# A change to a kernel

A Trainium2 kernel in raw Bass. Each change is traced through the code before it is run; then its result is given, and at the end why.

## The inputs

From the reference program:

~~~python
D_MODEL = 1024
BATCH = 1
SEQ = 128
DEPTH = 2
DEC_BATCH = 1
DEC_SEQ = 512
PAST_LEN = 128
GRID_W = 64
POS_BASE = 10000.0
N_EVEN = (DEPTH + 1) // 2
N_ODD = DEPTH // 2
N_DIR = 2
A_HEADS = 12
A_HEAD_DIM = 64
D_A = A_HEADS * A_HEAD_DIM
DECAY_LORA = 64
AAA_LORA = 64
GATE_LORA = 128
B_GROUPS = 4
B_GROUP_DIM = 64
D_B = B_GROUPS * B_GROUP_DIM
D_C = 512
CONV_WIDTH = 31
D_HEADS = 4
D_HEAD_DIM = 128
D_D = D_HEADS * D_HEAD_DIM
CHUNK = 128
N_EXPERTS = 16
D_EXPERT = 1024
EC_FACTOR = 2
RMS_EPS = 1e-6
LN_EPS = 1e-5
GN_EPS = 64e-5
kernel_name = 'hybrid_rwkv7_fnet_conformer_gmlp_ec_moe_diffusion_step'
~~~

The reference program's inputs, by name, type and shape:

~~~text
x_prompt: float32 [1, 128, 1024]
x_sample: float32 [1, 512, 1024]
state_wkv: float32 [1, 1, 2, 12, 64, 64]
c: float32 [1, 1024]
c_ctx: float32 [1024]
mod_w: float32 [2, 1024, 6144]
mod_b: float32 [2, 6144]
norm_mix: float32 [2, 1024]
norm_ffn: float32 [2, 1024]
final_norm: float32 [1024]
ev_w_in: float32 [1, 1024, 2560]
ev_w_out: float32 [1, 1024, 1024]
ev_mu_rkv: float32 [1, 3, 768]
ev_mu_wag: float32 [1, 3, 1024]
ev_w0: float32 [1, 2, 768]
ev_w1: float32 [1, 2, 1024, 64]
ev_w2: float32 [1, 2, 64, 768]
ev_a0: float32 [1, 2, 768]
ev_a1: float32 [1, 2, 1024, 64]
ev_a2: float32 [1, 2, 64, 768]
ev_g1: float32 [1, 1024, 128]
ev_g2: float32 [1, 128, 768]
ev_k_k: float32 [1, 768]
ev_k_a: float32 [1, 768]
ev_r_k: float32 [1, 12, 64]
ev_gn_w: float32 [1, 768]
ev_gn_b: float32 [1, 768]
od_w_in: float32 [1, 1024, 2048]
od_w_out: float32 [1, 1024, 1024]
od_conv_w: float32 [1, 31, 512]
od_conv_b: float32 [1, 512]
od_cln_g: float32 [1, 512]
od_cln_b: float32 [1, 512]
od_vln_g: float32 [1, 512]
od_vln_b: float32 [1, 512]
od_w_s: float32 [1, 4, 128, 128]
od_b_s: float32 [1, 4, 128]
moe_router: float32 [2, 1024, 16]
moe_router_b: float32 [2, 16]
moe_w_gate: float32 [2, 16, 1024, 1024]
moe_w_up: float32 [2, 16, 1024, 1024]
moe_w_down: float32 [2, 16, 1024, 1024]
~~~

## The kernel

This version passes the check below. Parts that the changes do not touch are left out, as marked.

~~~python
from contextlib import ExitStack, contextmanager
import numpy as np
import concourse.bass as bass
from concourse import mybir
ALU = mybir.AluOpType
ACT = mybir.ActivationFunctionType
AX = mybir.AxisListType
F32 = mybir.dt.float32
F32R = mybir.dt.float32r
U8 = mybir.dt.uint8
U32 = mybir.dt.uint32
P = 128
# ... lines 13 to 16 left out
NT = T // P
# ... lines 18 to 20 left out
HD = 64
# ... lines 22 to 37 left out
for _name, _w in (("ident", 128), ("headones", 128), ("rsel", E + 1), ("dft64", 256), ("posrow", 32), ("poscol", 256), ("tri", 1024), ("eye64", 64), ("sel", 20)):
    CST[_name] = (_n, _n + _w)
    _n += _w
NCST = _n
NKEEP = CST["rsel"][1]
HPV = dict(mu=0, w0=3, a0=5, k_k=7, k_a=8, r_k=9, gn_w=10, gn_b=11)
NHPV = 12
def bcast(ap, axis, n):
    ap = ap.unsqueeze(axis)
    shape = list(ap.shape)
    shape[axis] = n
    return ap.broadcast_to(shape)
def build(nc, t):
    ctx = ExitStack()
    with ctx:
# ... lines 53 to 56 left out
        def sem(name):
            if name.startswith(("slab", "act_done", "dve_done", "pool_done", "sp_done", "pe_done", "swdma")):
                if name not in lasting:
                    lasting[name] = ctx.enter_context(nc.semaphore(name))
                return lasting[name]
            if name not in passing:
                passing[name] = scope[-1].enter_context(nc.semaphore(name))
            return passing[name]
# ... lines 65 to 85 left out
        ps = ctx.enter_context(nc.psum_tensor("ps", [P, 8, 512], F32))
# ... lines 87 to 105 left out
        def routing_weights():
            tables = work["tables"]
            at = NCST - NKEEP - KC * 64 - 32
            return tables[:, at:at + KC * 64].rearrange("p (c r e) -> p c r e", c=KC, r=2), tables[:, at + KC * 64:]
# ... lines 110 to 117 left out
        def fold_router(dve, l):
# ... lines 119 to 124 left out
            for r in range(2):
                dve.tensor_tensor(wg[:, :, r, 0:E], wr, bcast(gain[:, 2 * l + 1, :, r], 2, E), ALU.mult).then_inc(dve_done, 1)
                dve.tensor_tensor(parts[:, r], wr.rearrange("p c e -> p e c"), bcast(mod[:, l, 3, :, r], 1, E), ALU.mult).then_inc(dve_done, 1)
# ... lines 128 to 132 left out
        def keep_route_bias(dve):
# ... lines 134 to 136 left out
            dve.tensor_tensor(route_bias[:, 0:ST], bcast(got[:, 0], 1, ST), bcast(br, 1, ST), ALU.add).then_inc(dve_done, 1)
# ... lines 138 to 141 left out
        def make_diag(pool, l):
            pool.wait_ge(sem("router_read"), 1).then_inc(sem("router_read"), -1)
            for r in range(2):
                pool.tensor_tensor(diag[:, r], bcast(ident, 1, KC), bcast(gain[:, 2 * l + 1, :, r], 2, P), ALU.mult).then_inc(pool_done, 1)
# ... lines 146 to 200 left out
        class Carve:
            def __init__(self, at=0):
                self.at = at
                self.area, self.size = work["area"], work["size"]
            def __call__(self, *shape, parts=P):
                n = int(np.prod(shape))
                ap = self.area[0:parts, self.at:self.at + n]
                self.at += n
                assert self.at <= self.size, self.at
# ... lines 210 to 217 left out
        act_done, dve_done, pool_done, sp_done = (sem(e + "_done") for e in ("act", "dve", "pool", "sp"))
        @contextmanager
        def mixer_memory(layer):
            with ExitStack() as mem:
# ... lines 222 to 224 left out
                m8 = mem.enter_context(nc.sbuf_tensor(f"m8_{layer}", [P, LEVELS, 2, 2 * HD], U8))
# ... lines 226 to 237 left out
        def expert_memory(layer):
            with ExitStack() as mem:
                def tile(name, shape, dt=F32):
                    work[name] = mem.enter_context(nc.sbuf_tensor(f"{name}_{layer}", shape, dt))
# ... lines 242 to 264 left out
        def spread_rates(pe):
            pe.wait_ge(sem("rate_ready"), 1).then_inc(sem("rate_ready"), -1)
            for tt in range(NT):
                last = pe.matmul(pair(0)[:, tt * P:(tt + 1) * P], bcast(tokstat[:, 1, tt], 1, P), ident, start=True, stop=True)
# ... lines 269 to 317 left out
        PAIR0 = (NT * 2 * 2 * 4 * P + NT * 2 * 2 * 2 * HD + NT * 2 * 2 * HD, NT * 2 * 2 * 4 * P + NT * 2 * 2 * 2 * HD + NT * 2 * 2 * HD + KC * 3 * P + 2 * P)
# ... lines 319 to 352 left out
        def mod_turn(pe, parts, bank=6):
# ... lines 354 to 361 left out
        def take_mods(dve, a, b, bank=6):
# ... lines 363 to 366 left out
            for i in range(b - a):
                dve.tensor_tensor(out[:, i], got[:, i], bcast(bias[:, i], 2, 2), ALU.add).then_inc(dve_done, 1)
# ... lines 369 to 371 left out
        def take_gain(dve, l, n):
            part, g = ((1, "norm_mix"), (4, "norm_ffn"))[n]
            dve.scalar_tensor_tensor(gain[:, 2 * l + n], mod[:, l, part], 1.0,
                                        bcast(V(g, 8 * l, 8 * l + 8), 2, 2), ALU.add, ALU.mult).then_inc(dve_done, 1)
            dve.wait_ge(dve_done, 1).then_inc(dve_done, -1)
        def opening():
# ... lines 378 to 392 left out
            m32 = spare[:, D + 2 * T:D + 2 * T + LEVELS * 4 * HD]
# ... lines 394 to 396 left out
            with stage() as block:
# ... lines 398 to 423 left out
                def _(pool):
# ... lines 425 to 435 left out
                    for c in range(KC):
                        g = x[:, c, 0:NS].rearrange("p (r w) -> p r w", w=64)
                        pos = bcast(row[:, c], 2, 64) if c < 4 else bcast(col[:, c - 4], 1, 8)
# ... lines 439 to 512 left out
                    def done(*names):
                        act.wait_ge(act_done, 1).then_inc(act_done, -1)
                        for name in names:
                            act.sem_inc(sem(name), 1)
# ... lines 517 to 546 left out
                    def done(n=1):
                        dve.wait_ge(dve_done, n).then_inc(dve_done, -n)
# ... lines 549 to 583 left out
                        dve.tensor_tensor(h[:, c, NS:T], x[:, c, NS:T], pair(0)[:, NS:T], ALU.mult).then_inc(sem("scaled_d"), 1)
                        if c:
                            prompt(c - 1)
                    prompt(KC - 1)
                    for c in range(KC):
                        mixed(c)
                    dve.wait_ge(sem("half_sigmoid"), 1).then_inc(sem("half_sigmoid"), -1)
                    dve.tensor_scalar(lora[:, 2], lora[:, 2], 0.5, 0.5, ALU.mult, ALU.add).then_inc(dve_done, 1)
                    done()
        def out_weights():
            late = Carve()(3, KC, 256)
            return [Carve(PAIR0[0])(KC, 256)] + [late[:, q] for q in range(3)]
        def load_out(sp, q, w):
            sp.dma_start(out_weights()[q], w[:, q * 256:(q + 1) * 256].rearrange("(c p) n -> p c n", p=P)).then_inc(sem(f"slab{q}"), 16)
        OUT_AT = (3, 2, 0, 1, 2, 0, 1, 2)
        def out_chunk(pe, m, c, first, last):
            mix = work["mix"]
            for a, b in ((0, NS), (NS, T)):
                mm = pe.matmul(pair(OUT_AT[m])[:, a:b], out_weights()[m // 2][:, c, m % 2 * P:(m % 2 + 1) * P], mix[:, (c + 1) % HP if c < HP else c, a:b], start=first, stop=last)
            return mm
        EARLY_OUT = [c for c in range(KC) if c != HP - 1]
        def even_heads():
            mix, lora, wk = work["mix"], work["lora"], work["area"]
            ca = Carve()
            mat = ca(NT, 2, 2, 4, P)
            xx = ca(NT, 2, 2, 2, HD)
            yw = ca(NT, 2, 2, HD)
            us = Carve(ca.at - NT * 4 * HD)(2, NT, P)
            assert ca.at == PAIR0[0]
            win = ca(KC, 3, P)
            w2 = ca(2, P)
            wg = ca(P)
            hpv = ca(NHPV)
            hv = ca(NHPV + 5)
            gnv = ca(2)
            ar = ca(2, NT, 2, P)
            nb = ca(2, NT, P)
            kp = ca(2, NT, P)
            tokm = ca(NT, 4, P)
            vtok = ca(NT, P)
            s0 = ca(2, NT, P)
            rs = ca(4, P)
            bon = ca(T)
            lw0 = ca(T)
            rel = ca(2, NT, P + 1)
            eP = ca(2, NT, P + 1)
            eN = rel
            ec = ca(2, NT)
            ctr = ca(NT)
            stin = ca(2, HD)
            sout = ca(2, HD)
            stmp = ca(2, P)
            ecc = ca(2, NT)
            proj, shf, rkv, kk = x[:, 0:2], x[:, 2:4], x[:, 4:7], x[:, 7]
            lw = (lw0, kk)
            icl = (proj[:, 0], shf[:, 0])
            ysb, yc, ysq, root, gate = proj[:, 0], proj[:, 1], lw0, rkv[:, 1], shf[:, 1]
            place = (1, 0, 1)
            headones = C("headones")
            eye64 = C("eye64")
            tri = C("tri").rearrange("p (z n) -> p z n", z=2)
            lv = work["m8"]
            invT = lambda g, z, hh, lo, hi: xx[lo:hi, g, z, 0, hh]
            inv = lambda g, z, hh, lo, hi: xx[lo:hi, g, 1 - z, 1, hh]
# ... lines 648 to 653 stand in the diff
            usf = us.rearrange("p z t n -> p (z t) n")
            halves = ((0, NS), (NS, T))
            Q, K, VV = 0, 1, 2
# ... lines 657 to 662 stand in the diff
                def _(sp):
                    wv, w2v = wqkv, wlow
                    stv = t["state"].rearrange("z q p v -> q p z v")
                    outv = t["st_out"].rearrange("z q p v -> q p z v")
                    def load_vectors(i):
                        sp.dma_start(hpv, t["hpv"][bass.ds(i, 1)].rearrange("a p n -> p (a n)")).then_inc(sem("hpv_in"), 16)
                    def load_weights(i):
                        for s in (K, Q, VV):
                            sp.dma_start(win[:, :, s], wv[bass.ds(i, 1), s].rearrange("a p c n -> p (a c) n")).then_inc(sem("win_in"), 16)
                        sp.dma_start(w2, w2v[bass.ds(i, 1), :, 0:2].rearrange("a p s n -> p (a s) n")).then_inc(sem("win_in"), 16)
                    def load_gate(i):
                        sp.dma_start(wg, w2v[bass.ds(i, 1), :, 2].rearrange("a p n -> p (a n)")).then_inc(sem("wg_in"), 16)
                    def load_state(i):
                        sp.dma_start(stin, stv[bass.ds(i, 1)].rearrange("a p z v -> p (a z) v")).then_inc(sem("state_in"), 16)
                    load_vectors(0)
                    load_state(0)
                    load_gate(0)
                    for n in range(HERE + BESIDE + RING, 2 * PARTS):
                        load_mods(sp, n)
                    sp.wait_ge(sem("slab_free"), RING).then_inc(sem("slab_free"), -RING)
                    sp.sem_inc(sem("invT_free"), 1)
                    sp.sem_inc(sem("sout_free"), 1)
                    with sp.Fori(0, HP - 1) as i:
                        sp.wait_ge(sem("hpv_free"), 1).then_inc(sem("hpv_free"), -1)
                        load_vectors(i + 1)
                        sp.wait_ge(sem("win_free"), 1).then_inc(sem("win_free"), -1)
                        load_weights(i + 1)
                        sp.wait_ge(sem("state_free"), 1).then_inc(sem("state_free"), -1)
                        load_state(i + 1)
                        sp.wait_ge(sem("sout_ready"), 1).then_inc(sem("sout_ready"), -1)
                        sp.dma_start(outv[bass.ds(i, 1)].rearrange("a p z v -> p (a z) v"), sout).then_inc(sem("state_out"), 16)
                        sp.wait_ge(sem("state_out"), 16).then_inc(sem("state_out"), -16)
                        sp.sem_inc(sem("sout_free"), 1)
                        sp.wait_ge(sem("wg_free"), 1).then_inc(sem("wg_free"), -1)
                        load_gate(i + 1)
                    sp.wait_ge(sem("hpv_free"), 1).then_inc(sem("hpv_free"), -1)
                    sp.wait_ge(sem("win_free"), 1).then_inc(sem("win_free"), -1)
                    load_out(sp, 0, t["ev_w_out"])
                    sp.wait_ge(sem("state_free"), 1).then_inc(sem("state_free"), -1)
                    sp.wait_ge(sem("sout_ready"), 1).then_inc(sem("sout_ready"), -1)
                    sp.dma_start(outv[HP - 1], sout).then_inc(sem("state_out"), 16)
                    sp.wait_ge(sem("mat_free"), 1).then_inc(sem("mat_free"), -1)
                    for q in range(1, 4):
                        load_out(sp, q, t["ev_w_out"])
                    sp.wait_ge(sem("wg_free"), 1).then_inc(sem("wg_free"), -1)
                    sp.wait_ge(sem("state_out"), 16).then_inc(sem("state_out"), -16)
                @block.tensor
                def _(pe):
                    HALF = ((0, HD), (HD, P))
                    def slot_read(n=1):
                        pe.wait_ge(sem("e_read"), n).then_inc(sem("e_read"), -n)
                    def project(s, q, chunks):
                        for c in chunks:
                            for a, b in halves:
                                last = pe.matmul(pair(q)[:, a:b], win[:, c, s], h[:, c, a:b], start=c == 0, stop=c == KC - 1)
                        if chunks[-1] == KC - 1:
                            last.then_inc(sem("e_ready"), 1)
                    def low_ranks(s, places):
                        for a, b in halves:
                            for z, q in enumerate(places):
                                last = pe.matmul(pair(q)[:, a:b], w2[z * HD:z * HD + HD, s], lora[z * HD:z * HD + HD, s, a:b], start=True, stop=True)
                                if b == T:
                                    last.then_inc(sem("e_ready"), 1)
                    def knorm(q):
# ... lines 727 to 742 left out
                        5: (lambda: slot_read(), lambda: knorm(1), lambda: project(Q, 0, (6, 7))),
                        6: (lambda: slot_read(2), lambda: project(VV, 0, (0, 1))),
                        7: (lambda: project(VV, 0, (2, 3)),),
                        8: (lambda: project(VV, 0, (4, 5)),),
                        9: (lambda: project(VV, 0, (6,)),),
                        10: (lambda: project(VV, 0, (7,)),),
                    }
                    def ahead(n):
                        for piece in FILL.get(n, ()):
                            piece()
                    def y_variance():
                        pe.wait_ge(sem("ysq_ready"), 1).then_inc(sem("ysq_ready"), -1)
                        for a, b in halves:
                            last = pe.matmul(pair(1)[:, a:b], headones, ysq[:, a:b], start=True, stop=True)
                        last.then_inc(sem("yvar_ready"), 1)
                    def old_state(j, bank):
                        pe.wait_ge(sem("s0_ready"), 1).then_inc(sem("s0_ready"), -1)
                        for q, (z, tt) in enumerate(steps[j]):
                            pe.matmul(ps[:, bank, q * P:(q + 1) * P], ar[:, z, tt, 0], s0[:, z, tt], start=True, stop=False)
                            for hh in range(2):
                                lo, hi = hh * HD, hh * HD + HD
                                last = pe.matmul(ps[:, bank, q * P + lo:q * P + hi], mat[:, tt, z, hh, 2], vtok[:, tt, lo:hi], start=False, stop=hh == 1)
                        last.then_inc(sem("r_ready"), 1)
                    def heads(following):
                        n = 0
                        for tt in range(NT):
                            if tt in QUERY_ENDS[:-1]:
                                pe.wait_ge(sem("feat_ready"), 1).then_inc(sem("feat_ready"), -1)
                            for z in range(2):
                                if n == 2:
                                    pe.wait_ge(sem("ymean_read"), 1).then_inc(sem("ymean_read"), -1)
                                if n >= 4:
                                    pe.wait_ge(sem("mat_read"), 2).then_inc(sem("mat_read"), -2)
                                for k, src in enumerate((nb, kp)):
                                    for hh in range(2):
                                        lo, hi = hh * HD, hh * HD + HD
                                        last = pe.matmul(ps[:, 4 + (n + 2 + hh) % 4, k * 256:(k + 1) * 256], src[lo:hi, z, tt], ar[lo:hi, z, tt], start=True, stop=True)
                                last.then_inc(sem("mat_ready"), 2)
                                n += 2
                            if tt == 0:
                                pe.wait_ge(sem("gate_read"), 1).then_inc(sem("gate_read"), -1)
                            if tt >= 2:
                                pe.wait_ge(sem("tok_copied"), 1).then_inc(sem("tok_copied"), -1)
                            for z in range(2):
                                pe.transpose(ps[:, tt % 2, z * P:(z + 1) * P], nb[:, z, tt], ident)
                                last = pe.transpose(ps[:, tt % 2, (2 + z) * P:(3 + z) * P], kp[:, z, tt], ident)
                            last.then_inc(sem("tok_ready"), 1)
                            if tt == 0:
                                bonus()
                            if tt == 3:
                                pe.wait_ge(sem("bonus_read"), 1).then_inc(sem("bonus_read"), -1)
                                for k in range(NT):
                                    last = pe.transpose(pair(1)[:, k * P:(k + 1) * P], rkv[:, VV, k * P:(k + 1) * P], ident)
                                last.then_inc(sem("vtok_ready"), 1)
                        pe.wait_ge(sem("vtok_copied"), 1).then_inc(sem("vtok_copied"), -1)
                        y_variance()
                        pe.wait_ge(sem("mat_read"), 4).then_inc(sem("mat_read"), -4)
                        pe.sem_inc(sem("mat_masked"), 1)
                        pe.wait_ge(sem("tok_copied"), 2).then_inc(sem("tok_copied"), -2)
                        old_state(0, 1)
                        seen = {"x_new": 0, "yw_copied": 0}
                        def upto(name, n):
                            if n > seen[name]:
# ... lines 806 to 835 stand in the diff
                                    for k, (lo, hi) in enumerate(HALF):
                                        to, te = HALF[1 - k]
                                        at = (z * 2 + hh) * HD
                                        last = pe.matmul(ps[to:te, 2 + u % 2, at:at + HD], mat[lo:hi, g, z, hh, 0, lo:hi], inv(g, z, hh, lo, hi), start=True, stop=True)
# ... lines 840 to 846 stand in the diff
                                    to, te = HALF[1 - z]
                                    last = pe.matmul(ps[lo:hi, 2 + u % 2, hh * HD:(hh + 1) * HD], mat[lo:hi, g, z, hh, 0, to:te], inv(g, z, hh, lo, hi), start=True, stop=True)
                            last.then_inc(sem("yw_ready"), 1)
                        def corner(g):
                            upto("yw_copied", NZ - NT + g + 1)
                            first, end, bank = CORNERS[g >= CORNERS[1][0]]
                            for hh in range(2):
                                for z, (lo, hi) in enumerate(HALF):
                                    at = (g - first) * P + hh * HD
                                    last = pe.matmul(ps[lo:hi, bank, at:at + HD], yw[lo:hi, g, 0, hh], invT(g, z, hh, lo, hi), start=True, stop=True)
                            if g == end - 1:
                                last.then_inc(sem("corner_ready"), 1)
                        for q in range(NZ + 2):
                            if q < NZ:
                                correct(q)
                            if 0 <= q - 2 < NZ - NT:
                                middle(q - 2)
                            elif q >= 2:
                                corner_middle(q - 2)
                            if q == NZ:
                                if following:
                                    slot_read()
                                corner(0)
                                corner(1)
                            if q == 1:
                                pe.wait_ge(sem("yvar_read"), 1).then_inc(sem("yvar_read"), -1)
                            if q == 2:
                                pe.wait_ge(sem("r_copied"), 1).then_inc(sem("r_copied"), -1)
                            if following and q == 2:
                                take_weights()
                            if following and q % 3 == 2 and q < 3 * KC:
                                project(K, 0, (q // 3,))
                        corner(2)
                        corner(3)
                        corner(4)
                        if following:
                            low_ranks(0, (2, 1))
                        else:
                            keep_busy(pe, 5, 8)
                        pe.wait_ge(sem("corner_copied"), 2).then_inc(sem("corner_copied"), -2)
                        pe.wait_ge(sem("blocks_copied"), 1).then_inc(sem("blocks_copied"), -1)
                        for j, cells in enumerate(steps):
                            if j:
                                old_state(j, 6)
                                if following:
                                    ahead(3 * j)
                                pe.wait_ge(sem("r_copied"), 1).then_inc(sem("r_copied"), -1)
                            for q, (z, tt) in enumerate(cells):
                                for hh in range(2):
                                    lo, hi = hh * HD, hh * HD + HD
                                    last = pe.matmul(ps[:, 7, q * P + lo:q * P + hi], mat[:, tt, z, hh, 0], rs[:, q, lo:hi], start=True, stop=True)
                            last.then_inc(sem("u_ready"), 1)
                            if following:
                                ahead(3 * j + 1)
                            if not following:
                                keep_busy(pe, 5, 3)
                            pe.wait_ge(sem("u_copied"), 1).then_inc(sem("u_copied"), -1)
                            if j == ST - 1:
                                break
                            if j == 1:
                                pe.wait_ge(sem("s_read"), 1).then_inc(sem("s_read"), -1)
                            for q, (z, tt) in enumerate(cells):
                                pe.matmul(ps[:, 4, q * P:(q + 1) * P], tokm[:, tt, 2 + z], vtok[:, tt], start=True, stop=False)
# ... lines 910 to 915 left out
                        for tt in range(NT):
# ... lines 917 to 920 left out
                            for z in range(2):
                                for hh, (lo, hi) in enumerate(HALF):
                                    pe.matmul(pair(3)[lo:hi, tt * P:(tt + 1) * P], us[:, z, tt, lo:hi], mat[:, tt, z, hh, 1], start=False, stop=False)
                            if tt == 0:
                                pe.wait_ge(sem("mat_joined"), 1).then_inc(sem("mat_joined"), -1)
                            for hh, (lo, hi) in enumerate(HALF):
                                last = pe.matmul(pair(3)[lo:hi, tt * P:(tt + 1) * P], vtok[:, tt, lo:hi], mat[:, tt, 0, hh, 3], start=False, stop=True)
# ... lines 928 to 970 left out
                def _(act):
                    def done(*names):
                        act.wait_ge(act_done, 1).then_inc(act_done, -1)
                        for name in names:
                            act.sem_inc(sem(name), 1)
# ... lines 976 to 1021 left out
                    def y_root():
                        act.wait_ge(sem("yvar_ready"), 1).then_inc(sem("yvar_ready"), -1)
                        act.activation(root, pair(1), ACT.Sqrt, scale=1.0 / HD, bias=eps[:, 2:3]).then_inc(act_done, 1)
                        done("yroot_ready")
                    def heads(following):
# ... lines 1027 to 1037 left out
                        for u in range(NZ):
                            g, w = u % NT, 4 * HD if u < NZ - NT else 2 * HD
                            act.wait_ge(sem("yw_ready"), 1).then_inc(sem("yw_ready"), -1)
                            act.activation(yw[:, g].rearrange("p z h n -> p (z h n)")[:, 0:w], ps[:, 2 + u % 2, 0:w], ACT.Copy).then_inc(sem("yw_copied"), 1)
# ... lines 1042 to 1045 left out
                        for first, end, bank in CORNERS:
                            n = end - first
                            act.wait_ge(sem("corner_ready"), 1).then_inc(sem("corner_ready"), -1)
                            act.activation(mat[0:HD, first:end, 0, :, 0, HD:P], ps[0:HD, bank, 0:n * P].rearrange("p (t h n) -> p t h n", t=n, h=2), ACT.Copy).then_inc(act_done, 1)
                            act.activation(mat[HD:P, first:end, 1, :, 0, 0:HD], ps[HD:P, bank, 0:n * P].rearrange("p (t h n) -> p t h n", t=n, h=2), ACT.Copy).then_inc(act_done, 1)
# ... lines 1051 to 1120 left out
                def _(pool):
# ... lines 1122 to 1125 left out
                    with pool.Fori(0, HP) as i:
# ... lines 1127 to 1136 left out
                        pool.tensor_copy(xx.rearrange("p g z k h n -> p (g z k h) n"), bcast(eye64, 1, NT * 8)).then_inc(pool_done, 1)
# ... lines 1138 to 1144 left out
                def _(dve):
                    def done(n=1):
                        dve.wait_ge(dve_done, n).then_inc(dve_done, -n)
# ... lines 1148 to 1158 left out
                    def decay(z, lw=lw):
# ... lines 1160 to 1167 left out
                        dve.tensor_tensor(rel[:, z, :, 1:P + 1], rel[:, z, :, 1:P + 1], bcast(ctr, 2, P), ALU.subtract).then_inc(dve_done, 1)
# ... lines 1169 to 1234 left out
                        dve.sem_inc(sem("feat_ready"), 1)
                        if k == len(QUERY_ENDS) - 2:
                            dve.sem_inc(sem("invT_free"), 2 if following else 1)
                    def y_centred():
                        dve.wait_ge(sem("ymean_ready"), 1).then_inc(sem("ymean_ready"), -1)
                        dve.scalar_tensor_tensor(yc, pair(2), -1.0 / HD, ysb, ALU.mult, ALU.add).then_inc(dve_done, 1)
                        done()
                        dve.sem_inc(sem("yc_ready"), 1)
                    def y_rate(k):
                        if k == 0:
                            dve.wait_ge(sem("yroot_ready"), 1).then_inc(sem("yroot_ready"), -1)
                        dve.reciprocal(root[:, k * 160:(k + 1) * 160], root[:, k * 160:(k + 1) * 160]).then_inc(dve_done, 1)
                        done()
                    def y_scaled():
                        dve.tensor_tensor(yc, yc, root, ALU.mult).then_inc(dve_done, 1)
                        done()
                    def y_shifted():
                        dve.tensor_scalar(yc, yc, gnv[:, 0:1], gnv[:, 1:2], ALU.mult, ALU.add).then_inc(dve_done, 1)
                        done()
                        dve.tensor_tensor(yc, yc, bon, ALU.add).then_inc(dve_done, 1)
                        done()
                    def y_gated(slot):
                        dve.wait_ge(sem("gate_copied"), 1).then_inc(sem("gate_copied"), -1)
                        dve.tensor_tensor(mix[:, slot].rearrange("p a n -> p (a n)"), yc, gate, ALU.mult).then_inc(dve_done, 1)
                        done()
                    def bonus():
                        dve.wait_ge(sem("bonus_copied"), 1).then_inc(sem("bonus_copied"), -1)
                        dve.tensor_tensor(bon, shf[:, 0], rkv[:, VV], ALU.mult).then_inc(dve_done, 1)
                        dve.tensor_copy(gnv, hv[:, HPV["gn_w"]:HPV["gn_w"] + 2]).then_inc(dve_done, 1)
                        done(2)
                    def tail(n, i):
                        if n < 4:
                            y_rate(n)
                        elif n == 4:
                            y_scaled()
                        elif n == 5:
                            y_shifted()
                        elif n == 6:
                            y_gated(slice(i, i + 1))
                        else:
                            bonus()
                            dve.sem_inc(sem("tail_done"), 1)
                    def old_states():
                        dve.wait_ge(sem("state_in"), 16).then_inc(sem("state_in"), -16)
                        for hh in range(2):
                            lo, hi = hh * HD, hh * HD + HD
                            dve.tensor_scalar(s0[lo:hi, 0, 0, lo:hi], stin[lo:hi, 0], ec[lo:hi, 0, 0:1], None, ALU.mult).then_inc(dve_done, 1)
                            dve.tensor_scalar(s0[lo:hi, 1, ST - 1, lo:hi], stin[lo:hi, 1], ec[lo:hi, 1, ST - 1:ST], None, ALU.mult).then_inc(dve_done, 1)
                        dve.tensor_tensor(ecc[:, 0, 1:ST], ec[:, 0, 0:ST - 1], ec[:, 0, 1:ST], ALU.mult).then_inc(dve_done, 1)
                        dve.tensor_tensor(ecc[:, 1, 0:ST - 1], ec[:, 1, 0:ST - 1], ec[:, 1, 1:ST], ALU.mult).then_inc(dve_done, 1)
                        done(6)
                        dve.sem_inc(sem("s0_ready"), 1)
                        dve.sem_inc(sem("state_free"), 1)
                    def heads(i, following):
                        n = 0
                        for tt in range(NT):
                            for z in range(2):
                                for hh in range(2):
                                    dve.wait_ge(sem("mat_ready"), 1).then_inc(sem("mat_ready"), -1)
                                    dve.tensor_tensor(mat[:, tt, z, hh].rearrange("p k n -> p (k n)"), ps[:, 4 + (n + 2) % 4], tri[:, z], ALU.mult).then_inc(sem("mat_read"), 1)
                                    n += 1
                            if tt == 0:
                                old_states()
                        dve.wait_ge(sem("invT_reset"), 1).then_inc(sem("invT_reset"), -1)
# ... lines 1299 to 1309 stand in the diff
                            for g in range(NT):
                                dve.tensor_copy(mat[lo:hi, g, :, :, 0, lo:hi], xx[P - hi:P - lo, g, :, 0]).then_inc(dve_done, 1)
                        done(2 * NT)
                        dve.sem_inc(sem("blocks_copied"), 1)
                        def advance(j):
                            dve.wait_ge(sem("s_ready"), 1).then_inc(sem("s_ready"), -1)
                            if j == 0:
                                dve.wait_ge(sem("sout_free"), 1).then_inc(sem("sout_free"), -1)
                            dve.tensor_tensor(stmp[:, 0:2], ps[:, 4, 0:2 * P].rearrange("p (u n) -> p u n", u=2), cells_of(s0f, j), ALU.add).then_inc(dve_done, 1)
                            done()
                            for z, nx in ((0, j + 1), (1, ST - 2 - j)):
                                dve.scalar_tensor_tensor(s0[:, z, nx], stmp[:, z], ecc[:, z, nx:nx + 1], headones, ALU.mult, ALU.mult).then_inc(dve_done, 1)
                            done(2)
                            dve.sem_inc(sem("s0_ready"), 1)
                            if j == 0:
                                for hh in range(2):
                                    lo, hi = hh * HD, hh * HD + HD
                                    for z in range(2):
                                        dve.tensor_scalar(sout[lo:hi, z], ps[lo:hi, 4, (2 + z) * P + lo:(2 + z) * P + hi], ec[lo:hi, z, ST:ST + 1], None, ALU.mult).then_inc(dve_done, 1)
                                done(4)
                                dve.sem_inc(sem("sout_ready"), 1)
                                dve.sem_inc(sem("s_read"), 1)
                        if following:
                            vectors()
                            shift(K)
                            decay(0)
                        advance(0)
                        if following:
                            decay(1)
                            key_features(0)
                        advance(1)
                        if following:
                            key_features(1)
                            normed_k()
                        advance(2)
                        if following:
                            norm_features(0)
                            norm_features(1)
                            shift(Q)
                            key_queries(True)
                            shift(VV)
                            bonus_input()
                            queries(0, True)
                        y_centred()
                        dve.sem_inc(sem("ymean_read"), 1)
                        if following:
                            queries(1, True)
                        if not following:
                            for k in range(4):
                                y_rate(k)
                            y_scaled()
                            y_shifted()
                            y_gated(slice(0, 1))
                    dve.wait_ge(sem("s0_zero"), 1).then_inc(sem("s0_zero"), -1)
                    vectors()
                    shift(K)
                    decay(0)
                    decay(1, (lw0, bon))
                    key_features(0)
                    key_features(1)
                    normed_k()
                    norm_features(0)
                    norm_features(1)
                    shift(Q)
# ... lines 1374 to 1449 left out
        def routing(l):
# ... lines 1451 to 1528 left out
            def route_vector(dve):
                def done(n=1):
                    dve.wait_ge(dve_done, n).then_inc(dve_done, -n)
# ... lines 1532 to 1537 left out
                dve.tensor_tensor(lg, route_sums()[:, :, 0:E], bcast(tokstat[:, 1], 2, E), ALU.mult).then_inc(dve_done, 1)
# ... lines 1539 to 1543 left out
                dve.tensor_tensor(lg, lg, bcast(mx, 2, E), ALU.subtract).then_inc(sem("lg_ready"), 1)
# ... lines 1545 to 1549 left out
                dve.tensor_tensor(aff, aff, bcast(mx, 2, E), ALU.mult).then_inc(sem("aff_ready"), 1)
# ... lines 1551 to 1555 left out
                def at(n):
                    return (80 if n < CAPP // 8 else 32 + E), slice(8 * n, 8 * n + 8)
                def where(n):
                    top, k = at(n)
                    dve.max_index(pick[0:top, k], m8v[0:top, k], left[0:top, n % 3]).then_inc(dve_done, 1)
                for n in range(CAPS // 8):
                    top, k = at(n)
# ... lines 1563 to 1587 left out
                dve.copy_predicated(idx[0:CAPS, 0:E], first_wins, idx_a).then_inc(dve_done, 1)
# ... lines 1589 to 1594 left out
        def experts(l):
# ... lines 1596 to 1622 left out
            with stage() as block:
# ... lines 1624 to 1696 left out
                def _(pe):
# ... lines 1698 to 1700 left out
                    def samples(m, c):
                        kind, ee = MATRICES[m]
                        for to, taken in ((0, "y_low"), (64, "y_high")):
                            last = pe.matmul(ps[to:to + CAPS, bank_of(kind, ee)], XS[ee][:, c, 0:CAPS], raw[:, slot(l, 2 * m + c // 4), c % 4, 8 * to:8 * to + 512],
                                             start=c == 0, stop=c == KC - 1, tile_position=(0, to))
                            if c == 0 and to == 0 and m % 2 == 0:
# ... lines 1707 to 1710 left out
                    def prompts(m, c):
                        kind, ee = MATRICES[m]
                        for to in range(0, P, 32):
                            last = pe.matmul(ps[to:to + 32, bank_of(kind, ee) + 1, 0:256], XS[ee][:, c, CAPS:], raw[:, slot(l, 2 * m + c // 4), c % 4, 8 * to:8 * to + 256],
                                             start=c == 0, stop=c == KC - 1, tile_position=(0, to))
                            if c == 0 and to == 0 and m % 2 == 1:
# ... lines 1717 to 1770 left out
                    for q in range(4):
# ... lines 1772 to 1783 left out
                        for k in range(2):
                            at = 32 * (2 * k + q // 2)
                            last = pe.matmul(sum_place(2 * q + k)[:, NS:T], last_y[at:at + CAPP, 512 + q % 2 * P:512 + (q % 2 + 1) * P], slot_hot[at:at + CAPP, NS:T], start=False, stop=True, tile_position=(at, 0))
# ... lines 1787 to 1833 left out
                def _(dve):
# ... lines 1835 to 1848 left out
                    def shift_xs(ee):
                        dve.wait_ge(sem("xs_turned"), 1).then_inc(sem("xs_turned"), -1)
                        dve.sem_inc(sem(f"xtok{ee}_free"), 1)
                        for r, a, b in ((0, 0, CAPS), (1, CAPS, CAP)):
                            dve.tensor_tensor(XS[ee][:, :, a:b], across(4 * ee)[:, :, a:b], bcast(mod[:, l, 3, :, r], 2, b - a), ALU.add).then_inc(dve_done, 1)
# ... lines 1854 to 1912 left out
        def odd_mixer():
# ... lines 1914 to 1924 left out
            assert cv.at <= LOW
# ... lines 1926 to 1944 left out
            with stage() as block:
# ... lines 1946 to 1957 left out
                def _(pe):
# ... lines 1959 to 1986 left out
                    def mixed(hd):
                        q = take("dve")
                        for a, n in ((0, 4), (NS, 1)):
                            pe.matmul(place(q)[:, a:a + n * P].rearrange("p (t n) -> p t n", n=P), ones[0:1, :], bcast(bs[:, hd], 1, n), start=True, stop=False)
# ... lines 1991 to 2170 left out
                def _(dve):
# ... lines 2172 to 2191 left out
                    def taps(c, first, last):
                        for k in range(first, last):
                            src = xp[:, c, k:k + WO]
                            to = acc[:, c] if k % 2 == 0 else acc2
                            if k >= 2:
                                dve.wait_ge(sem("tap"), 1).then_inc(sem("tap"), -1)
                            if k == 0:
                                dve.tensor_scalar(to, src, cw[:, c, 0:1], V("conv_b", c, c + 1), ALU.mult, ALU.add).then_inc(sem("tap"), 1)
                            elif k == 1:
                                dve.tensor_scalar(to, src, cw[:, c, 1:2], None, ALU.mult).then_inc(sem("tap"), 1)
                            else:
                                dve.scalar_tensor_tensor(to, src, cw[:, c, k:k + 1], to, ALU.mult, ALU.add).then_inc(sem("tap"), 1)
# ... lines 2204 to 2282 left out
def _constants():
# ... lines 2284 to 2286 left out
        lo, hi = CST[name]
        cst[:, lo:hi] = np.asarray(a, np.float32).reshape(P, hi - lo)
    put("ident", np.eye(P))
    put("headones", (p[:, None] // HD == p[None, :] // HD))
# ... lines 2291 to 2305 left out
    put("eye64", np.tile(np.eye(HD), (2, 1)))
    put("sel", np.tile(np.eye(32)[:, 0:20], (4, 1)))
    m8 = np.zeros((P, LEVELS, 2, HD), np.float32)
    si, ti = s % HD, np.arange(HD)[None, :]
    for lev in range(LEVELS):
        b = 2 ** lev
        same = (si // (2 * b) == ti // (2 * b)) & (si // b != ti // b)
        m8[:, lev, 0] = same & (si < ti)
        m8[:, lev, 1] = same & (si > ti)
# ... lines 2315 to 2317 left out
        both = np.stack([np.cos(a), np.sin(a)], axis=1) / np.sqrt(n * 64.0)
# ... lines 2319 to 2321 left out
def kernel(**inputs):
# ... lines 2323 to 2337 left out
    arrays = {
# ... lines 2339 to 2341 left out
        "state": a["state_wkv"][0, 0].transpose(0, 1, 3, 2).reshape(2, HP, P, HD),
# ... lines 2343 to 2354 left out
    t["st_out"] = nc.dram_tensor("out_state", (2, HP, P, HD), F32, kind="ExternalOutput").ap()
# ... lines 2356 to 2361 left out
    state = np.asarray(r["out_state"]).reshape(2, 2 * HP, HD, HD).transpose(0, 1, 3, 2)
    return np.ascontiguousarray(y[NS:])[None], np.ascontiguousarray(y[:NS])[None], np.ascontiguousarray(state)[None, None]
~~~

## The check

Each version is built for the chip and then run in the instruction-level simulator with its race detector on. The run must end, and the outputs must be finite and agree with the reference within bounds. A version can fail by a data race, a semaphore race, a deadlock, NaN or inf, wrong values, a read of memory that it has not written, or a refusal by the build. The simulator fills memory that was never written with NaN and refuses most reads of bytes that still belong to an earlier tile.

## Change 1, to the kernel above

~~~diff
--- before.py
+++ after.py
@@ -648,6 +648,7 @@
             slotT = lambda z, hh: z * 2 * HD + hh * HD
             slotN = lambda z, hh: (1 - z) * 2 * HD + hh * HD
             zbank = lambda q: (4, 6)[q % 2]
+            zcol = lambda q: q // 2 % 2 * 4 * HD
             CORNERS = ((0, 2, 0), (2, NT, 1))
             NZ = LEVELS * NT
             s0f = s0.rearrange("p z t n -> p (z t) n")
@@ -657,6 +658,9 @@
             QUERY_ENDS = (0, 3, NT)
             def cells_of(ap, j):
                 return ap[:, j:NT + ST - j:NT + ST - 1 - 2 * j]
+            def changed(ap, z, lev):
+                b = 2 ** lev
+                return ap.rearrange("p k (u s n) -> p k u s n", s=2, n=b)[:, :, :, 1 - z]
             steps = [[(0, j), (1, ST - 1 - j)] + ([(0, ST), (1, ST)] if j == 0 else []) for j in range(ST)]
             with stage() as block:
                 @block.sync
@@ -806,30 +810,30 @@
                                 pe.wait_ge(sem(name), n - seen[name]).then_inc(sem(name), seen[name] - n)
                                 seen[name] = n
                         def correct(q):
-                            g, zb = q % NT, zbank(q)
-                            upto("x_new", q - 1)
+                            g, zb, zc = q % NT, zbank(q), zcol(q)
+                            upto("x_new", 2 * (q - 3))
                             if q >= NT:
                                 upto("yw_copied", q - NT + 1)
                             if q < NT:
                                 for k, (lo, hi) in enumerate(HALF):
                                     to, te = HALF[1 - k]
-                                    pe.matmul(ps[to:te, zb, 0:4 * HD].rearrange("p (u n) -> p u n", u=4), eye64[lo:hi],
+                                    pe.matmul(ps[to:te, zb, zc:zc + 4 * HD].rearrange("p (u n) -> p u n", u=4), eye64[lo:hi],
                                               mat[lo:hi, g, :, :, 0, lo:hi].rearrange("p z h n -> p (z h) n"), start=True, stop=True)
                             for z in range(2):
                                 for hh in range(2):
                                     if q >= NT:
                                         for lo, hi in HALF:
-                                            pe.matmul(ps[lo:hi, zb, slotT(z, hh):slotT(z, hh) + HD], yw[lo:hi, g, z, hh], invT(g, z, hh, lo, hi), start=True, stop=True)
+                                            pe.matmul(ps[lo:hi, zb, zc + slotT(z, hh):zc + slotT(z, hh) + HD], yw[lo:hi, g, z, hh], invT(g, z, hh, lo, hi), start=True, stop=True)
                                     for k, (lo, hi) in enumerate(HALF):
                                         if q >= NZ - NT and k == z:
                                             continue
                                         to, te = HALF[1 - k] if q >= NT else (lo, hi)
                                         lhs, rhs = (invT(g, z, hh, lo, hi), yw[lo:hi, g, z, hh]) if q >= NT else (mat[lo:hi, g, z, hh, 0, lo:hi], eye64[lo:hi])
-                                        last = pe.matmul(ps[to:te, zb + 1, slotN(z, hh):slotN(z, hh) + HD], lhs, rhs, start=True, stop=True)
+                                        last = pe.matmul(ps[to:te, zb + 1, zc + slotN(z, hh):zc + slotN(z, hh) + HD], lhs, rhs, start=True, stop=True)
                             last.then_inc(sem("z_ready"), 1)
                         def middle(u):
                             g = u % NT
-                            upto("x_new", u + 1)
+                            upto("x_new", 2 * (u + 1))
                             upto("yw_copied", u - 1)
                             for z in range(2):
                                 for hh in range(2):
@@ -840,7 +844,7 @@
                             last.then_inc(sem("yw_ready"), 1)
                         def corner_middle(u):
                             g = u % NT
-                            upto("x_new", u + 1)
+                            upto("x_new", 2 * (u + 1))
                             upto("yw_copied", u - 1)
                             for hh in range(2):
                                 for z, (lo, hi) in enumerate(HALF):
@@ -1299,11 +1303,14 @@
                         for q in range(NZ):
                             g = q % NT
                             dve.wait_ge(sem("z_ready"), 1).then_inc(sem("z_ready"), -1)
-                            dve.copy_predicated(xx[:, g].rearrange("p z k h n -> p z k (h n)"), bcast(lv[:, q // NT], 2, 2),
-                                                ps[:, zbank(q):zbank(q) + 2, 0:4 * HD].rearrange("p k (z n) -> p z k n", z=2)).then_inc(sem("x_new") if q < NZ - NT else dve_done, 1)
+                            lev = q // NT
+                            for z in range(2):
+                                at = zcol(q) + z * 2 * HD
+                                dve.copy_predicated(changed(xx[:, g, z].rearrange("p k h n -> p k (h n)"), z, lev), changed(bcast(lv[:, lev, z], 1, 2), z, lev),
+                                                    changed(ps[:, zbank(q):zbank(q) + 2, at:at + 2 * HD], z, lev)).then_inc(sem("x_new") if q < NZ - NT else dve_done, 1)
                             if q >= NZ - NT:
-                                done()
-                                dve.sem_inc(sem("x_new"), 1)
+                                done(2)
+                                dve.sem_inc(sem("x_new"), 2)
                             if q % 3 == 2 and q < 3 * KC:
                                 tail(q // 3, i)
                         for lo, hi in ((0, HD), (HD, P)):
~~~

### Trace

**Step 1. The diff in order.**
- `zcol` is new: column offset `q // 2 % 2 * 4 * HD`, so 0 or 256, inside the PSUM bank pair from `zbank`.
- `changed` is new: it splits 128 columns into (u, s, n) with n = 2**lev and keeps s = 1 - z.
- `correct(q)`: `upto("x_new", q - 1)` becomes `upto("x_new", 2 * (q - 3))`. All matmul outputs in banks 4 to 7 move by `zc`.
- `middle` and `corner_middle`: `u + 1` becomes `2 * (u + 1)`.
- DVE loop: one `copy_predicated` per q becomes two, one per z, over half the columns. `x_new` rises by 2 per q, and the tail uses `done(2)` and `sem_inc(..., 2)`.

**Step 2. Addresses.** The constant `NT` is 5: `halves` splits T at NS, the prompt tiles end at T, and `y_rate` covers four pieces of 160 columns, so T = 640. By `zbank` and `zcol`:
- q=0: banks 4,5, columns 0..255.
- q=1: banks 6,7, columns 0..255.
- q=2: banks 4,5, columns 256..511.
- q=3: banks 6,7, columns 256..511.
- q=4: banks 4,5, columns 0..255 again.

The largest end is 256 + 256 = 512, the bank width. No matmul leaves its bank.

**Step 3. `changed` and the mask.** Do the kept columns contain every true mask element? For z=0 the mask is `same & (si < ti)`. Within a block of 2b, ti is then in the upper half, s=1, and `1 - z` is 1. For z=1, `si > ti` puts ti in the lower half, s=0, and `1 - z` is 0. At lev 0, 128 columns give u=64, n=1; at b=32 they give u=2, n=32, and 2b=64 never straddles two heads. The lines that duplicate `m8` over heads are left out, but `work["m8"]` is declared with 2*HD columns and was read at that width before. Dropped columns had a false mask, so the values are unchanged.

**Step 4. Operand shapes.** `xx[:, g, z]` becomes [P, k, 128], then [P, 2, u, n]. `bcast(lv[:, lev, z], 1, 2)` becomes the same with a zero step over k. The `ps` slice, two banks by 128 columns, becomes [P, 2, u, n]. All three agree. Only one tensor input is a PSUM tensor; the mask and destination are in SBUF, so the one-PSUM-input warning in the Trainium skill's PSUM page is respected.

**Step 5. Counts of `x_new`.** For q < NZ - NT each copy adds 1, two per q. For the last NT, `done(2)` takes both `dve_done` increments and `sem_inc` adds 2. PE's last `corner_middle(NZ - 1)` takes the total to 2*NZ, so nothing remains for the next head. In `correct`, q = 0..3 gives an argument at most 0, and `n > seen[name]` is false. `middle(0)` at q=2 asks for 2, which copy 0 supplies without needing any later PE work. No deadlock follows.

**Step 6. Byte reuse.** `correct(4)` rewrites columns 0..255 of banks 4,5. It asks for 2 copies, both halves of q=0, which `middle(0)` has already waited for, so those bytes are free. In general `2 * (q - 3)` covers copies through q-4, precisely the last user of the slot. For q >= NT, `invT` and `inv` of cell g come from copy q-5, also covered, and `yw_copied` at q-NT+1 covers `yw`. Byte overlap is closed.

**Step 7. Unwritten PSUM at the last level.** When `q >= NZ - NT and k == z`, some N slots are skipped. Their columns, including 256..511, were filled earlier by the feature matmuls, which write `k * 256:(k + 1) * 256` for k=0,1 in all four banks 4 to 7. The reads are stale but written, as they were in columns 0..255 before.

**Step 8. Bank sharing.** What orders `correct(2)` on PE against DVE's copy of q=0? Both use banks 4 and 5.
- Before: `upto("x_new", q - 1)` at q=2 asked for 1, so copy 0 was finished before bank 4 was written. For every q, copy q-2, the last reader of the pair, was complete.
- Now: `correct(2)` asks for -2, no wait at all. PE issues `correct(0)`, `correct(1)`, `correct(2)`, and only then `middle(0)`, the first wait on `x_new`.
- At q=1 the loop waits on `yvar_read`. The printed code does not make that increment follow copy 0; `yvar_ready` comes from matmuls issued earlier, and the square root is taken on ACT.

So PE writes `ps[..., 4, 256:512]` while DVE may read `ps[:, 4:6, 0:128]` or `128:256`, over all 128 partitions. The columns are disjoint but bank and quadrants are the same.

**Step 9. A middle and a late trip.** At q=10, the previous iteration's `middle(7)` waited for 16, copies 0..7. `correct(10)` asks for 14 and `yw_copied` 6, neither of which involves copy 8. Copy 8 reads banks 4,5 at column 0; `correct(10)` writes banks 4,5 at column 256. At q=NZ-1, copy q-2 is likewise not waited for. The unordered pair recurs on almost every trip.

**Step 10. Is disjoint columns enough?** The Trainium skill's PSUM page says that a TensorE write and a VectorE read in one bank and quadrant at the same time raise `PSUM_COLLISION`, even at disjoint columns, with no arbitration by the hardware. The surrounding code keeps that rule: at j == 1 PE waits for `s_read` before writing bank 4 columns 0..255, although the `sout` reads it waits for take columns 256..511 of that bank. `middle` likewise alternates banks 2 and 3, waiting for the copy two trips back.

**Step 11. Remaining places.** Two DVE copies of one q write disjoint z parts of `xx`; the following block copies run after the last `done(2)`. Every z matmul uses `start=True` with no accumulation, so cleared has_written bits lose nothing. After the loop, banks 4, 6 and 7 are reused only after `corner_middle(NZ - 1)` has seen all 2*NZ increments and `blocks_copied` has been awaited.

**Step 12. Weighing.** Values, counts, shapes and byte reuse hold. A remaining fault is the PE write into banks 4/5 or 6/7 while DVE reads the other half of the same banks, first possible at `correct(2)` against copy 0. No printed line orders them. The forecast is a data race in the form of a PSUM bank conflict; the doubt is whether the detector judges by bank or by bytes alone, in which case the version would pass.

Verdict before the run: it fails with a data race (chance of passing: 30 in 100).

### Result

The version failed with a data race.

~~~text
PsumBankConflict: PSUM bank conflict (core 0): DVE READ(ps) and the earlier PE WRITE(ps) both use PSUM bank 4, partitions 0-31, and nothing orders them: the earlier instruction is PE instruction #505 and engine DVE is only synchronized with PE instructions through #493.
Prior Instruction I-1135 :  PE Matmult out=[dt.float32@ps_set+2304:[[4096, 64], [1, 256]]] in=[dt.float32@wk_0_set+2078784:[[32416, 64], [512, 4], [1, 64]], dt.float32@tables_0_set+107296:[[1652, 64], [1, 64]]] start_tensor_calc=True stop_tensor_calc=True tile_size=(64, 64) tile_position=(64, 0) 
Current Instruction I-8650 : DVE CopyPredicated out=[dt.float32@wk_0_set+10241:[[32416, 128], [2, 128]]] in=[dt.uint8@m8_0_set+1:[[1536, 128], [0, 2], [2, 64]], dt.float32@ps_set+2049:[[4096, 128], [512, 2], [2, 64]]]  update:S[x_new]++1
~~~

## Trying a fix

Step 8 found this. The PE write at ps+2304 is bank 4, column 256, in `correct(2)`; the DVE read at ps+2049 is copy 0 of that bank. The repair is a wait for both copies of q-2 at that line, the only one that dropped the bank's ordering.

~~~diff
--- before.py
+++ after.py
@@ -812,5 +812,5 @@
                         def correct(q):
                             g, zb, zc = q % NT, zbank(q), zcol(q)
-                            upto("x_new", 2 * (q - 3))
+                            upto("x_new", 2 * (q - 1))
                             if q >= NT:
                                 upto("yw_copied", q - NT + 1)
~~~

With two increments per q, `2 * (q - 1)` covers copies 0 to q-2, so both reads of the bank pair end before `correct(q)` writes it. `middle(q - 2)` then asks for the same total, so no wait is counted twice, and the order equals that of the passing kernel. Copy q-2 needs no later PE work, so a deadlock is unlikely. The remaining risk is a value or count fault in the halved copies that this conflict hid. Chance of passing: 90 in 100.

The patched version passed the check.

The run confirms that waiting for both copies of q-2 ends the conflict, and that the halved copies give right values, which the failing run had not reached; the patched version was not run on a chip. The patch cures the fault. It gives up the four-slot run-ahead: `zcol` still alternates columns, but PE again waits for the last user of the bank pair. `changed` and the two copies per q stay.

## Why change 1 failed

The rule is from the Trainium skill's PSUM page: TensorE and VectorE must not use one bank and 32-partition quadrant together, even at disjoint columns. Before the change, `upto("x_new", q - 1)`, with one increment per copy, protected the same matmuls. On a chip, wherever the accesses overlap, the page gives `PSUM_COLLISION`, status 1004 and wrong read data.

The trace in hindsight. The forecast was right, and steps 8 and 10 decided it. The result settles step 12's doubt "whether the detector judges by bank or by bytes alone": disjoint columns did not satisfy it.

Step 11 is likely false in "reused only after ... `blocks_copied` has been awaited": `low_ranks(0, (2, 1))` writes `pair(2)` before that wait, and `pair(2)` is likely banks 4 and 5, since `ymean_read` guards their first reuse in the feature loop. The definition of `pair` is left out. The block copies read `xx`, so the 2*NZ increments are what protect those banks, in the patched version too. Step 8's remark on `yvar_read` and step 3's on `m8` rested partly on left-out lines.

To carry over. When a change splits a PSUM bank into column slots and relaxes the producer's wait to match, check every pair of accesses by two different engines among TensorE, ScalarE and VectorE, reads and writes alike, by bank and quadrant, because disjoint columns do not separate them.
